# A change to a kernel

A Trainium2 kernel in Tile. Each change is traced through the code before it is run; then its result is given, and at the end why.

## The inputs

From the reference program:

~~~python
D_MODEL = 1024
BATCH = 1
SEQ = 512
DEPTH = 1
CTX_LEN = 256
GRID_W = 64
N_HEADS = 8
HEAD_DIM = 64
D_ATT = N_HEADS * HEAD_DIM
WIN_ROWS_MAX = 8
WIN_COLS = 16
D_CONV = 512
CONV_WIDTH = 31
N_GROUPS = 4
EXPERTS_PER_GROUP = 8
N_EXPERTS = N_GROUPS * EXPERTS_PER_GROUP
TOP_K_IN_GROUP = 2
D_EXPERT = 512
MOE_BLOCK = 128
NORM_EPS = 1e-6
NEG_INF = -1e30
Q0 = 0
K0 = Q0 + D_ATT
V0 = K0 + D_ATT
GLU0 = V0 + D_ATT
GA0 = GLU0 + 2 * D_CONV
GB0 = GA0 + D_MODEL
D_IN = GB0 + D_MODEL
CHUNK = 64
Q_BLOCK = 2 * CHUNK
N_FOX_HEADS = 8
N_SB_HEADS = 8
FOX_WIDTH = N_FOX_HEADS * HEAD_DIM
SB_WIDTH = N_SB_HEADS * HEAD_DIM
MIX_WIDTH = FOX_WIDTH + SB_WIDTH
IN_COLS = 3 * FOX_WIDTH + N_FOX_HEADS + 3 * SB_WIDTH
PEER_HEADS = 8
PEER_N_KEYS = 128
PEER_N_EXPERTS = PEER_N_KEYS * PEER_N_KEYS
PEER_TOPK = 16
PEER_D_KEY = 256
PEER_HALF = PEER_D_KEY // 2
PEER_TOKEN_BLOCK = 128
N_MOD = 6
EPS = 1e-6
_drawn_inputs = setup_inputs
def setup_inputs(seed=0):
    out = dict(first_inputs(seed))
    for name, value in second_inputs(seed + 1).items():
        if name != "x":
            out[name + "_2"] = value
    return out
def setup_inputs(seed=0):
    import zlib
    import numpy as np
    out = dict(_drawn_inputs(seed))
    spreads = {}
    factors = {'b_mod': 3.417,
     'norm_mix': 6.575,
     'rpb': 8.0,
     'conv_b': 7.935,
     'conv_ln_g': 7.16,
     'conv_ln_b': 8.0,
     'norm_ffn': 3.116,
     'b_router_group': 6.872,
     'b_router_expert': 8.0}
    for name, (base, spread) in spreads.items():
        noise = np.random.default_rng([zlib.crc32(name.encode()), seed]).standard_normal(out[name].shape)
        drawn = base * np.exp(spread * noise) if base else spread * noise
        out[name] = __import__('jax').numpy.asarray(drawn.astype(out[name].dtype))
    for name, factor in factors.items():
        out[name] = (out[name] * factor).astype(out[name].dtype)
    return out
~~~

## The kernel

This version passes the check below. Parts that the changes do not touch are left out, as marked.

~~~python
import itertools
from contextlib import ExitStack
import numpy as np
import concourse.bass as bass
import concourse.tile as tile
from concourse import mybir
from concourse.bass import ds
F32 = mybir.dt.float32
F32R = mybir.dt.float32r
BF = mybir.dt.bfloat16
I32 = mybir.dt.int32
U32 = mybir.dt.uint32
# ... lines 13 to 16 left out
T = 512
D = 1024
KD = 8
# ... lines 20 to 65 left out
class Loader:
# ... lines 67 to 77 left out
    def add(self, key, ap, pools=("A",)):
        self.units.append((key, ap, pools))
    def pump(self):
        while self.next < len(self.units):
            key, ap, allowed = self.units[self.next]
# ... lines 83 to 93 left out
            self.live[key] = e
            self.next += 1
    def has(self, key):
        return key in self.live
    def get(self, key):
        return self.live[key][0]
    def free(self, key):
        self.live.pop(key)[1] = False
        for _, _, fifo in self.pools.values():
# ... lines 103 to 105 left out
class Splitter:
# ... lines 107 to 112 left out
    def add_cols(self, key, k, parts, only=None):
        n = UNIT // k // parts
        for i in range(parts) if only is None else (only,):
            self.todo.append((key, k, 0, k, i * n, (i + 1) * n, i == parts - 1))
    def add_rows(self, key, k, parts, only=None):
        n = k // parts
        for i in range(parts) if only is None else (only,):
            self.todo.append((key, k, i * n, (i + 1) * n, 0, UNIT // k, i == parts - 1))
# ... lines 121 to 126 left out
    def pump(self, limit):
        while self.todo and len(self.ready) < limit:
            if self.todo[0] is None:
                return
            key, k, k0, k1, lo, hi, last = self.todo[0]
            if self.pool is None or not self.ld.has(key):
                return
            self.todo.pop(0)
            v = self.ld.get(key).rearrange("p (k n) -> p k n", k=k)[:, k0:k1, lo:hi]
            H = self.pool.tile([128, k1 - k0, hi - lo], F32R, name="wH", tag="wH", bufs=self.ahead + 1)
            L = self.pool.tile([128, k1 - k0, hi - lo], F32R, name="wL", tag="wL", bufs=self.ahead + 1)
            self.kern.split(H, L, v, self.low)
            if last:
                self.ld.free(key)
            self.ready.append((key, H, L))
    def get(self, key, pump=True):
        self.pump(1)
        k, H, L = self.ready.pop(0)
        assert k == key, (k, key)
# ... lines 146 to 148 left out
class Fill:
    def __init__(self, gens, total):
        self.g = itertools.chain.from_iterable(gens)
        self.left = total
        self.credit = 0.0
    def run(self, us):
        self.credit += us
        while self.credit > 0:
            c = next(self.g, None)
            if c is None:
                self.left = 0.0
                self.credit = 0.0
                return
            self.credit -= c
            self.left -= c
    def finish(self):
        self.run(1e9)
class Kern:
# ... lines 167 to 189 left out
    def split(self, H, L, x, low="v"):
        self.nc.scalar.copy(H, x)
        (self.nc.vector if low == "v" else self.nc.gpsimd).tensor_tensor(out=L, in0=x, in1=H, op=OP.subtract)
    def mm3(self, ps, a, b, start, stop, skip=False):
        te = self.nc.tensor
        te.matmul(ps, a[0], b[0], start=start, stop=False, skip_group_check=skip)
        te.matmul(ps, a[0], b[1], start=False, stop=False, skip_group_check=skip)
        te.matmul(ps, a[1], b[0], start=False, stop=stop, skip_group_check=skip)
# ... lines 198 to 213 left out
    def rms(self, ps_pool, sm, x, n):
        nc = self.nc
        ss = ps_pool.tile([128, n], F32, name="ss", tag="st", bufs=1)
        for k in range(KD):
            sq = sm.tile([128, n * 128], F32, name="sq", tag="sq", bufs=2)
            nc.scalar.activation(sq, x[:, k], AF.Square)
            for j in range(n):
                nc.tensor.matmul(ss[:, j:j + 1], sq[:, j * 128:(j + 1) * 128], self.c("ones")[:, 0:1],
# ... lines 222 to 224 left out
    def modulated(self, sm, x, bc, n, a, sh, H, L, hf=None):
# ... lines 226 to 232 left out
        for k in range(KD):
            t = sm.tile([128, n * 128], F32, name="mt", tag="sq", bufs=2)
# ... lines 235 to 275 left out
    def plan(self):
# ... lines 277 to 282 left out
        if "b1" in on:
# ... lines 284 to 290 left out
            for u in range(6, 10):
                ld.add(("in", u), ap["w_in"][u])
                sp.add_cols(("in", u), 8, 2)
                for _ in range(4):
# ... lines 295 to 343 left out
        if "peer" in on:
            seen = set()
            for s in self.peer_plan():
# ... lines 347 to 350 left out
                key = ({"q": "wq", "d": "d", "u": "u"}[s[0]], i)
                if key not in seen:
                    seen.add(key)
                    ld.add(key, ap[{"q": "w_q", "d": "t_dn", "u": "t_up"}[s[0]]][i])
                if s[0] == "q":
                    sp.add_cols(key, 8, 2, half)
                else:
                    sp.add_rows(key, 16 if s[0] == "d" else 2, 2, half)
# ... lines 359 to 366 left out
    def mod_unit(self, which, u, ps, sm):
# ... lines 368 to 377 left out
        sb = sm.tile([128, 256], F32, name="modsb", tag="modsb", bufs=2)
        nc.scalar.copy(sb, pt[:, :256])
        self.mod_pend = (which, u, sb)
    def mod_flush(self, ps, pt=None):
# ... lines 382 to 384 left out
        which, u, sb = self.mod_pend
# ... lines 386 to 389 left out
        for h in range(2):
            nc.tensor.matmul(pm[:, h, :], sb[:, h * 128:(h + 1) * 128], self.c("msel"), start=True, stop=True)
# ... lines 392 to 397 left out
                                    in1=self.p("b_ada")[:, 2 * u:2 * u + 2], op=OP.add)
    def mul_cols(self, out, g, sc):
        self.nc.vector.scalar_tensor_tensor(out, sc, 1.0, g, op0=OP.add, op1=OP.mult)
    def debug_start(self):
        nc = self.nc
        with ExitStack() as es:
            ps = es.enter_context(self.tc.tile_pool(name="psd", bufs=1, space=PSUM))
            sm = es.enter_context(self.tc.tile_pool(name="smd", bufs=1))
            self.mod_start(sm)
            for u in range(24):
                self.mod_unit("m1", u, ps, sm)
            for u in range(24):
                self.mod_unit("m2", u, ps, sm)
            self.mod_flush(ps)
        self.xT = self.xp.tile([128, KD, T], F32, name="xT", tag="xT")
        nc.scalar.dma_start(out=self.xT, in_=self.ap["x_dbg"])
    def do_b1(self):
        nc, tc, ap = self.nc, self.tc, self.ap
        with ExitStack() as es:
            hp = es.enter_context(tc.tile_pool(name="h", bufs=1))
            sm = es.enter_context(tc.tile_pool(name="sm", bufs=1))
            self.mod_start(sm)
            wp = es.enter_context(tc.tile_pool(name="w", bufs=1))
            self.sp.use(wp)
            ap_ = es.enter_context(tc.tile_pool(name="att", bufs=1))
            hH = hp.tile([128, KD, T], F32R, name="hH", tag="hH")
            hL = hp.tile([128, KD, T], F32R, name="hL", tag="hL")
            x = self.xp.tile([128, KD, T], F32, name="xT", tag="xT")
            for k in range(2):
                nc.scalar.dma_start(out=x[:, 4 * k:4 * k + 4], in_=ap["x"][:, 4 * k:4 * k + 4])
            with ExitStack() as qs:
                qkv = qs.enter_context(tc.tile_pool(name="qkv", bufs=1))
                qT = qkv.tile([128, 4, T], F32, name="qT")
                kT = qkv.tile([128, 4, T + CTX], F32, name="kT")
                v = qkv.tile([128, 6, 512], F32, name="v")
                with tc.tile_pool(name="hc", bufs=1) as hcp, tc.tile_pool(name="ps1", bufs=1, space=PSUM) as ps:
                    cx = ap_.tile([128, KD, CTX], F32, name="cx", tag="u")
                    nc.scalar.dma_start(out=cx, in_=ap["ctx"])
                    hcH = ap_.tile([128, KD, CTX], F32R, name="hcH", tag="attH")
                    hcL = ap_.tile([128, KD, CTX], F32R, name="hcL", tag="attL")
                    bc = self.rms(ps, sm, x, 4)
                    rb = hcp.tile([128, T], F32, name="rb")
                    nc.scalar.copy(rb, bc)
                    bc = self.rms(ps, sm, cx, 2)
                    rbc = hcp.tile([128, CTX], F32, name="rbc")
                    nc.scalar.copy(rbc, bc)
                    for u in range(8):
                        self.mod_unit("m1", u, ps, sm)
                    self.mod_flush(ps)
                    self.mul_cols(self.amul, self.p("norm_mix"), self.mod1[:, 8:16, 0])
                    self.mul_cols(self.amulc, self.p("norm_mix"), self.mod1[:, 8:16, 1])
                    self.modulated(sm, x, rb, 4, self.amul, self.mod1[:, 0:8, 0], hH, hL)
                    for m in range(8):
                        if m == 2:
                            self.modulated(sm, cx, rbc, 2, self.amulc, self.mod1[:, 0:8, 1], hcH, hcL)
                        H, L = self.sp.get(("in", m // 2))
                        pt = ps.tile([128, T], F32, name="pt", tag="mm", bufs=2)
                        for k in range(KD):
                            self.mm3(pt, (H[:, k], L[:, k]), (hH[:, k], hL[:, k]), k == 0, k == KD - 1)
                        if m < 4:
                            nc.scalar.mul(qT[:, m], pt, 0.125)
                        else:
                            pc = ps.tile([128, CTX], F32, name="pc", tag="mod", bufs=1)
                            for k in range(KD):
                                self.mm3(pc, (H[:, k], L[:, k]), (hcH[:, k], hcL[:, k]), k == 0, k == KD - 1)
                            nc.scalar.copy(kT[:, m - 4, :T], pt)
                            nc.scalar.copy(kT[:, m - 4, T:], pc)
                    for _ in self.value_steps(("in", 4), ps, (hH, hL), v, (hcH, hcL), "mm"):
                        pass
                u_t = ap_.tile([128, 4, T + 30], F32, name="u", tag="u")
                attH = ap_.tile([128, 4, T], F32R, name="attH", tag="attH")
                attL = ap_.tile([128, 4, T], F32R, name="attL", tag="attL")
# ... lines 470 to 482 stand in the diff
                    for k in range(8):
                        H, L = w[k // 4]
                        self.mm3(pv[:, j - j0], (s[0][:, k, o:o + 128], s[1][:, k, o:o + 128]),
                                 (H[:, k % 4], L[:, k % 4]), k == 0 and j == j0, k == 7, skip=True)
                        if k % 2:
                            yield 0.66
                self.evac(v[:, j0:j0 + 2, u * 256:(u + 1) * 256], pv)
    def dmaj_steps(self, key, h, ps, out, kn=8, tag="fl", pump=True):
        H, L = self.sp.get(key, pump)
        pt = ps.tile([128, T], F32, name="pt", tag=tag, bufs=2)
        for k in range(kn):
            self.mm3(pt, (H[:, k], L[:, k]), (h[0][:, k], h[1][:, k]), k == 0, k == kn - 1)
            yield 0.66
        out(pt)
    def dmaj(self, key, h, ps, kn=8):
        H, L = self.sp.get(key)
        pt = ps.tile([128, T], F32, name="pt", tag="mm", bufs=2)
        for k in range(kn):
            self.mm3(pt, (H[:, k], L[:, k]), (h[0][:, k], h[1][:, k]), k == 0, k == kn - 1)
        return pt
    def attention1(self, hH, hL, qT, kT, v, u_t, attH, attL, wp, sm):
        nc, tc, ap = self.nc, self.tc, self.ap
        with tc.tile_pool(name="a1", bufs=1) as a1, tc.tile_pool(name="ps2", bufs=1, space=PSUM) as ps:
            def glu(m):
                pt = self.dmaj(("in", 6 + m // 2), (hH, hL), ps)
                if m < 4:
                    nc.scalar.copy(u_t[:, m, 15:15 + T], pt)
                else:
                    sg = sm.tile([128, T], F32, name="sg", tag="sq", bufs=2)
                    nc.scalar.activation(sg, pt, AF.Sigmoid)
                    nc.vector.tensor_tensor(out=u_t[:, m - 4, 15:15 + T], in0=u_t[:, m - 4, 15:15 + T],
                                            in1=sg, op=OP.mult)
            fill = []
            m = 8
            for g in range(8):
                fill.append(lambda g=g: glu(g))
                for _ in range(2):
                    fill.append(lambda m=m: self.mod_unit("m1", m, ps, sm))
                    m += 1
            for m in range(8):
                fill.append(lambda m=m: self.mod_unit("m2", m, ps, sm))
            bias = self.xp.tile([128, 4, 14, 64], F32, name="bias", tag="xT")
            def load_bias(h):
                nc.gpsimd.dma_start(out=bias[:, h % 4], in_=ap["rpbx"][h])
                nc.gpsimd.tensor_tensor(out=bias[:, h % 4], in0=bias[:, h % 4],
                                        in1=self.c("band").unsqueeze(1).to_broadcast([128, 14, 64]), op=OP.add)
            def scores(hp, i):
                loc = [ps.tile([128, T], F32, name=f"loc{s}", tag=f"loc{s}") for s in range(2)]
                cxs = [ps.tile([128, CTX], F32, name=f"cxs{s}", tag=f"cxs{s}") for s in range(2)]
                q = [qT[64 * s:64 * s + 64, hp, i * 128:(i + 1) * 128] for s in range(2)]
                for s in range(2):
                    nc.tensor.matmul(loc[s], q[s], kT[64 * s:64 * s + 64, hp, :T], start=True, stop=True)
                for s in range(2):
                    nc.tensor.matmul(cxs[s], q[s], kT[64 * s:64 * s + 64, hp, T:], start=True, stop=True)
                off = 6 - 2 * i
                res = []
                m1 = a1.tile([128, 8], F32, name="m1", tag="m1", bufs=2)
                for s in range(2):
                    nc.vector.tensor_reduce(out=m1[:, 2 + s:3 + s], in_=cxs[s], axis=AX.X, op=OP.max)
                    P = a1.tile([128, T + CTX], F32, name="P", tag="P", bufs=4)
                    nc.vector.tensor_tensor_reduce(
                        out=P[:, :T], in0=loc[s],
                        in1=bias[:, (2 * hp + s) % 4].rearrange("p b c -> p (b c)")[:, off * 64:(off + 8) * 64],
                        scale=1.0, scalar=-3e38, op0=OP.add, op1=OP.max, accum_out=m1[:, s:s + 1])
                    nc.vector.tensor_scalar(m1[:, 4 + s:5 + s], m1[:, s:s + 1], m1[:, 2 + s:3 + s], -1.0,
                                            op0=OP.max, op1=OP.mult)
                    s1 = a1.tile([128, 4], F32, name="s1", tag="s1", bufs=4)
                    nc.scalar.activation(P[:, T:], cxs[s], AF.Exp, bias=m1[:, 4 + s:5 + s], accum_out=s1[:, 1:2])
                    nc.scalar.activation(P[:, :T], P[:, :T], AF.Exp, bias=m1[:, 4 + s:5 + s], accum_out=s1[:, 0:1])
                    res.append((P, s1))
                return res
# ... lines 554 to 569 left out
            def pv(hp, i, PTs):
                if i == 0:
                    pvs[hp] = ps.tile([128, T], F32, name="pv", tag="pv")
# ... lines 573 to 585 left out
            nf = len(fill)
            done = 0
            pend = None
            for n, (hp, i) in enumerate(steps):
# ... lines 590 to 595 left out
                while done < mid:
                    fill[done]()
                    done += 1
                PTs = turn(hp, i, Ps)
                while done < goal:
                    fill[done]()
                    done += 1
                pv(hp, i, PTs)
    def merge(self, hp, hH, hL, u_t, attH, attL, ap_, wp, sm):
        nc, tc, ap = self.nc, self.tc, self.ap
        with tc.tile_pool(name="mg", bufs=1) as mg, tc.tile_pool(name="ps3", bufs=1, space=PSUM) as ps:
# ... lines 607 to 623 left out
            def step(n):
                for _ in range(n):
                    next(conv, None)
            m2 = 8
            h = (hH, hL)
# ... lines 629 to 645 left out
            for _ in conv:
                pass
# ... lines 648 to 667 left out
            for k in range(4):
# ... lines 669 to 671 left out
                self.split(yH[:, k], yL[:, k], y[:, k])
            zH = hp.tile([128, KD, T], F32R, name="zH", tag="hH")
            zL = hp.tile([128, KD, T], F32R, name="zL", tag="hL")
            for m in range(8):
# ... lines 676 to 678 left out
                self.split(zH[:, m], zL[:, m], gB[:, m])
# ... lines 680 to 684 left out
    def do_moe(self):
        nc, tc, ap, ld = self.nc, self.tc, self.ap, self.ld
        x = self.xT
        with ExitStack() as es:
            mp = es.enter_context(tc.tile_pool(name="moe", bufs=1))
            hH = mp.tile([128, 4, D], F32R, name="htH")
            hL = mp.tile([128, 4, D], F32R, name="htL")
# ... lines 692 to 698 left out
            with tc.tile_pool(name="rt", bufs=1) as rp, tc.tile_pool(name="psr", bufs=1, space=PSUM) as ps:
# ... lines 700 to 703 left out
                for j in range(4):
                    for c in range(2):
# ... lines 706 to 709 left out
                        self.split(hH[:, j, o], hL[:, j, o], t1.rearrange("p a b -> p (a b)"))
            with ExitStack() as e2:
# ... lines 712 to 716 left out
                for quad in range(8):
                    xg = self.dispatch(wk, ps, hH, hL, lambda j, k: slot[:, k, j, quad:quad + 1], 256)
# ... lines 719 to 727 left out
            self.overflow(mp, hH, hL, over, orow, grow, blk)
# ... lines 729 to 833 left out
    def dispatch(self, wk, ps, hH, hL, slot, n):
# ... lines 835 to 842 left out
        for k0 in range(0, KD, g):
            pt = ps.tile([128, g, n], F32, name="pd", tag="pd", bufs=2)
            for k in range(k0, k0 + g):
                for j in range(4):
                    for i, h in enumerate((hH, hL)):
# ... lines 848 to 916 left out
    def overflow(self, mp, hH, hL, over, orow, grow, blk):
# ... lines 918 to 920 left out
        with tc.tile_pool(name="ov", bufs=1) as wk, tc.tile_pool(name="pso", bufs=1, space=PSUM) as ps:
            with tc.For_i(0, nov, 1) as i:
# ... lines 923 to 930 left out
                wd = [load("w_ed", u).rearrange("p (k n) -> p k n", k=2) for u in range(2)]
                xg = self.dispatch(wk, ps, hH, hL, lambda j, k: over[:, k, j:j + 1], CAP)
                PT = wk.tile([128, 1, T], F32R, name="PT", tag="PT")
                gs = self.turned(wk, PT[:, 0], orow, grow, self.c("pcol")[:, 0:1], CAP)
                gu = []
                for w in (wg, wu):
                    pt = ps.tile([128, 512], F32, name="gu", tag="gu", bufs=2)
                    gu.append(pt)
                    for k in range(KD):
                        nc.tensor.matmul(pt[:CAP], xg[:, k], w[k // 4][:, k % 4], start=k == 0, stop=k == KD - 1)
                a = self.swiglu(wk, gu[0], gu[1], CAP)
                tp = ps.tile([128, 4, CAP], F32, name="tp", tag="pd", bufs=2)
                for f in range(4):
                    nc.tensor.transpose(tp[:, f], a[:CAP, f * 128:(f + 1) * 128], self.c("ident")[:CAP, :CAP])
                aT = wk.tile([128, 4, CAP], F32, name="aT", tag="aT")
                nc.vector.tensor_copy(aT, tp)
                Y = [ps.tile([128, 512], F32, name=f"Y{h}", tag=f"Y{h}") for h in range(2)]
                for f in range(4):
                    for h in range(2):
                        nc.tensor.matmul(Y[h][:CAP], aT[:, f], wd[f // 2][:, f % 2, h * 512:(h + 1) * 512],
                                         start=f == 0, stop=f == 3)
                yH = wk.tile([128, 1, D], F32R, name="yH")
                yL = wk.tile([128, 1, D], F32R, name="yL")
                self.y_parts(Y, CAP, gs, yH[:, 0], yL[:, 0])
                self.combine(ps, yH, yL, PT, 1, CAP)
                nc.vector.tensor_scalar(over, over, -float(CAP), None, op0=OP.add)
                nc.vector.tensor_scalar(orow, orow, -float(CAP), None, op0=OP.add)
    def rstd_ln(self, r, ss, scale, bias):
        self.nc.scalar.activation(r, ss, AF.Ln, scale=scale, bias=bias)
        self.nc.scalar.activation(r, r, AF.Exp, scale=-0.5)
    def norm_twice(self, ps, sm):
        nc, x = self.nc, self.xT
        V = nc.vector
        g = self.p("final_norm")
        og = sm.tile([128, KD, 2], F32, name="og")
        V.memset(og, 1.0)
        V.tensor_tensor(out=og[:, :, 1], in0=g, in1=g, op=OP.mult)
        ss = ps.tile([128, 4, 2], F32, name="ss", tag="st", bufs=1)
        for k in range(KD):
            sq = sm.tile([128, T], F32, name="sq", tag="sq", bufs=2)
            if k % 2:
                V.tensor_tensor(out=sq, in0=x[:, k], in1=x[:, k], op=OP.mult)
            else:
                nc.scalar.activation(sq, x[:, k], AF.Square)
            for j in range(4):
                nc.tensor.matmul(ss[:, j], sq[:, j * 128:(j + 1) * 128], og[:, k],
                                 start=(k == 0 and j == 0), stop=(k == KD - 1 and j == 3), skip_group_check=True)
        r1, r2, t = [sm.tile([128, 4], F32, name=n) for n in ("r1", "r2", "rt")]
        self.rstd_ln(r1, ss[:, :, 0], 1.0 / D, self.eps)
        V.tensor_tensor(out=t, in0=r1, in1=r1, op=OP.mult)
        V.tensor_tensor(out=t, in0=ss[:, :, 1], in1=t, op=OP.mult)
        self.rstd_ln(r2, t, 1.0 / D, self.eps)
        V.tensor_tensor(out=r2, in0=r1, in1=r2, op=OP.mult)
        both = ps.tile([128, T], F32, name="both", tag="bc", bufs=2)
        self.row_bcast(both, r2, 4)
        first = ps.tile([128, T], F32, name="first", tag="bc", bufs=2)
        self.row_bcast(first, r1, 4)
        return first, both
    def do_att2(self):
        nc, tc = self.nc, self.tc
        x = self.xT
        V = nc.vector
        nc.scalar.preload_act_table_set("natural_log_exp_and_others")
        self.mul_cols(self.amul, self.p("g_mix2"), self.mod2[:, 8:16])
        V.tensor_tensor(out=self.amul, in0=self.amul, in1=self.p("final_norm"), op=OP.mult)
        with ExitStack() as es:
            hp = es.enter_context(tc.tile_pool(name="h2", bufs=1))
            sm = es.enter_context(tc.tile_pool(name="sm2", bufs=1))
            self.sp.ahead = 2
            self.sp.use(es.enter_context(tc.tile_pool(name="w2", bufs=1)))
            qkv = es.enter_context(tc.tile_pool(name="qkv2", bufs=1))
# ... lines 1002 to 1011 stand in the diff
                    first, both = self.norm_twice(ps, sm)
                    self.modulated(sm, x, both, 4, self.amul, self.mod2[:, 0:8], hH, hL)
                    wait = [lambda k=k: V.scalar_tensor_tensor(x[:, k], x[:, k], self.p("final_norm")[:, k:k + 1],
                                                               first, op0=OP.mult, op1=OP.mult) for k in range(KD)]
                    decay = self.decays(ps, sm, h, Fb)
                    for m in range(8):
                        def out(pt):
                            if m < 4:
                                nc.scalar.mul(fq[:, m], pt, 0.125)
                            else:
                                nc.scalar.copy(fk[:, m - 4], pt)
                        if m == 0:
                            for _ in itertools.zip_longest(*(
                                    self.dmaj_steps(("in2", 0), h, ps,
                                                    lambda pt, m=m: nc.scalar.mul(fq[:, m], pt, 0.125), pump=m == 0)
                                    for m in range(2))):
                                pass
                        elif m > 1:
                            for _ in self.dmaj_steps(("in2", m // 2), h, ps, out):
                                pass
                        next(decay, None)
                        wait.pop(0)()
                    for _ in self.value_steps(("in2", 4), ps, h, fv):
                        next(decay, None)
# ... lines 1036 to 1048 stand in the diff
                    nc.vector.scalar_tensor_tensor(x[:, m], pt, self.mod2[:, 16 + m:17 + m], x[:, m],
                                                   op0=OP.mult, op1=OP.add)
        self.sp.ahead = 1
        self.sp.pool = None
    def decays(self, ps, sm, h, Fb):
        nc = self.nc
        V = nc.vector
        wf = self.p("w_f").rearrange("p (k n) -> p k n", k=8)
        wH = sm.tile([128, 8, 8], F32R, name="wfH")
        wL = sm.tile([128, 8, 8], F32R, name="wfL")
        self.split(wH, wL, wf)
        yield
        lf = ps.tile([128, 4, 8], F32, name="lf", tag="st", bufs=1)
        for j in range(4):
            o = slice(j * 128, (j + 1) * 128)
            for k in range(KD):
                self.mm3(lf[:, j], (h[0][:, k, o], h[1][:, k, o]), (wH[:, k], wL[:, k]), k == 0, k == KD - 1)
        z, e, logf = [sm.tile([128, 4, 8], F32, name=n) for n in ("fz", "fe", "logf")]
        V.tensor_tensor(out=z, in0=lf, in1=self.p("b_fg").unsqueeze(1).to_broadcast([128, 4, 8]), op=OP.add)
        V.scalar_tensor_tensor(e, z, -1.0, z, op0=OP.mult, op1=OP.min)
        nc.scalar.activation(e, e, AF.Exp)
        nc.scalar.activation(e, e, AF.Ln, bias=1.0)
        V.scalar_tensor_tensor(logf, z, 0.0, e, op0=OP.min, op1=OP.subtract)
        yield
        p = ps.tile([128, T], F32, name="fc", tag="st", bufs=1)
        for j in range(4):
            nc.tensor.matmul(p[:8, j * 128:], logf[:, j], self.c("triones")[:, :T - j * 128], start=j == 0, stop=j == 3,
                             skip_group_check=True)
        F = sm.tile([8, T], F32, name="F")
        nc.scalar.mul(F, p[:8], -1.0)
        yield
        for hd in range(8):
            p = ps.tile([128, T], F32, name="fb", tag="bc", bufs=2)
            nc.tensor.matmul(p, self.c("ident")[:8, hd:hd + 1].to_broadcast([8, 128]), F, start=True, stop=True)
            V.tensor_copy(Fb[:, hd], p)
            yield
    def head_norm(self, ps, sm, pv, fo, g, out, ssum=None):
        nc = self.nc
        V = nc.vector
        sq = sm.tile([128, T], F32, name="sq", tag="sq", bufs=2)
        nc.scalar.activation(sq, pv, AF.Square)
        V.tensor_copy(fo, pv)
        yield
        st = ps.tile([128, T], F32, name="st", tag="st", bufs=1)
        for j in range(4):
            nc.tensor.matmul(st[:, 2 * j:2 * j + 2], sq[:, j * 128:(j + 1) * 128], self.c("hsel"),
                             start=True, stop=True)
        r = sm.tile([128, 8], F32, name="rstd", tag="rstd", bufs=2)
        if ssum is None:
            self.rstd_ln(r, st[:, :8], 1.0 / 64, self.eps)
        else:
            V.scalar_tensor_tensor(r, ssum, EPS, ssum, op0=OP.mult, op1=OP.mult)
            V.scalar_tensor_tensor(r, st[:, :8], 1.0 / 64, r, op0=OP.mult, op1=OP.add)
            self.rstd_ln(r, r, 1.0, 0.0)
        yield
# ... lines 1104 to 1110 stand in the diff
        V.tensor_copy(negu, self.c("negu"))
        def proj(m):
# ... lines 1113 to 1119 stand in the diff
            S = [ps.tile([128, T], F32, name=f"S{s}", tag=f"S{s}") for s in range(2)]
            for s in range(2):
                nc.tensor.matmul(S[s][:, i * 128:n], self.idb, negu, start=True, stop=False, skip_group_check=True)
            for s in range(2):
                nc.tensor.matmul(S[s][:, :n], fq[64 * s:64 * s + 64, hp, i * 128:n], fk[64 * s:64 * s + 64, hp, :n],
                                 start=False, stop=True, skip_group_check=True)
            res = []
            for s in range(2):
                P = fx.tile([128, T], F32, name="P", tag="P", bufs=2)
                m = fx.tile([128, 1], F32, name="m", tag="m", bufs=4)
                V.tensor_tensor_reduce(out=P[:, :n], in0=S[s][:, :n], in1=Fb[:, 2 * hp + s, :n], scale=-1.0,
                                       scalar=3e38, op0=OP.add, op1=OP.min, accum_out=m)
                nc.scalar.activation(P[:, :n], P[:, :n], AF.Exp, bias=m, scale=-1.0, accum_out=ssum[:, hp, i, s:s + 1])
                res.append(P)
            return res
        def turn(hp, i, Ps):
            PTs = []
            for P in Ps:
                t1 = ps.tile([128, 4, 128], F32, name="t1", tag="tr", bufs=2)
                for c in range(i + 1):
                    nc.tensor.transpose(t1[:, c], P[:, c * 128:(c + 1) * 128], self.c("ident"))
                PT = fx.tile([128, 4, 128], F32, name="PT", tag="PT", bufs=3)
                PTs.append(PT)
                self.evac(PT[:, :i + 1], t1[:, :i + 1])
            return PTs
        pvs = {}
        def pv(hp, i, PTs):
            if i == 0:
                pvs[hp] = ps.tile([128, T], F32, name="pv", tag="pv")
            p = pvs[hp]
            for c in range(i + 1):
                for s in range(2):
                    hd = 2 * hp + s
                    nc.tensor.matmul(p[64 * s:64 * s + 64, i * 128:(i + 1) * 128], fv[:, c, hd * 64:(hd + 1) * 64],
                                     PTs[s][:, c], start=c == 0, stop=c == i, skip_group_check=True)
        norm = iter(())
        pend = None
        for n, (hp, i) in enumerate((hp, i) for hp in range(4) for i in range(4)):
            Ps = scores(hp, i)
            if pend:
                pv(*pend)
                if pend[1] == 3:
                    q = pend[0]
                    norm = self.head_norm(ps, sm, pvs[q], fq[:, q], self.p("g_fox"), fq[:, q],
                                          ssum[:, q].rearrange("p i s -> p (i s)"))
                    next(norm)
            fill.run(fill.left / (16 - n))
            next(norm, None)
            pend = (hp, i, turn(hp, i, Ps))
        fill.finish()
        pv(*pend)
# ... lines 1171 to 1177 stand in the diff
        V.tensor_copy(ltri, self.c("ltri"))
        nones = sb.tile([128, 128], F32R, name="nones")
        V.tensor_scalar(nones, self.c("ones"), -1.0, None, op0=OP.mult)
        negl = sb.tile([128, 128], BF, name="negl")
        V.tensor_copy(negl, self.c("negl"))
        units = {0: ((1, 0, 1, 128), (0, 128, 0, 256)), 2: [(j, j * 128, 2, 128) for j in range(3)],
                 3: [(j, j * 128, 3, 128) for j in range(4)]}
        width = {0: 384, 2: 384, 3: 512}
        diag = {0: (0, 128), 2: (256,), 3: (384,)}
        later = {0: ((0, 256, 1),), 2: ((256, 0, 2), (128, 0, 1)), 3: ((384, 0, 3), (256, 0, 2), (128, 0, 1))}
        Z, X, A = {}, {}, {}
        def scores(u):
            hp, b = u
            n = width[b]
            z = Z[u] = ps.tile([128, 2, 512], F32, name="z", tag="z", bufs=3)
            for j, o, qb, w in units[b]:
                for s in range(2):
                    r = slice(64 * s, 64 * s + 64)
                    nc.tensor.matmul(z[:, s, o:o + w], k[r, hp, j * 128:(j + 1) * 128], q[r, hp, qb * 128:qb * 128 + w],
                                     start=o == 0, stop=False, skip_group_check=True)
            for s in range(2):
                for o in diag[b]:
                    nc.tensor.matmul(z[:, s, o:o + 128], self.idb, negl, start=False, stop=True, skip_group_check=True)
            sp = sb.tile([128, 2, 512], F32, name="sp", tag="sp", bufs=4)
            H = sb.tile([128, 2, 512], F32R, name="H", tag="H", bufs=3)
            L = sb.tile([128, 2, 512], F32R, name="L", tag="L", bufs=3)
            zn, spn, Hn, Ln = z[:, :, :n], sp[:, :, :n], H[:, :, :n], L[:, :, :n]
            V.tensor_scalar(spn, zn, 80.0, None, op0=OP.min)
            nc.scalar.activation(spn, spn, AF.Exp)
            nc.scalar.activation(spn, spn, AF.Ln, bias=1.0)
            V.tensor_tensor(out=spn, in0=zn, in1=spn, op=OP.max)
            V.tensor_copy(Hn, spn)
            V.tensor_tensor(out=Ln, in0=spn, in1=Hn, op=OP.subtract)
            X[u] = (H, L, sp)
        def rest(u):
            z = Z.pop(u)
            n = width[u[1]]
            H, L, a = X.pop(u)
            for s in range(2):
                for x in (H, L):
                    nc.tensor.matmul(z[:, s, :n], ltri, x[:, s, :n], start=False, stop=False, skip_group_check=True)
                    for i, o, m in later[u[1]]:
                        nc.tensor.matmul(z[:, s, o:o + 128 * m].rearrange("p (m q) -> p m q", m=m), nones,
                                         x[:, s, i:i + 128].unsqueeze(1).to_broadcast([128, m, 128]), start=False,
                                         stop=x is L and m == 1, skip_group_check=True)
            nc.scalar.activation(a[:, :, :n], z[:, :, :n], AF.Exp)
            A[u] = a
        pvs = {}
        def pv(u):
            hp, b = u
            a = A.pop(u)
            if b == 0:
                pvs[hp] = ps.tile([128, T], F32, name="pv", tag="pv")
            for n, (j, o, qb, w) in enumerate(reversed(units[b])):
                for s in range(2):
                    hd = 2 * hp + s
                    nc.tensor.matmul(pvs[hp][64 * s:64 * s + 64, qb * 128:qb * 128 + w], v[:, j, hd * 64:(hd + 1) * 64],
                                     a[:, s, o:o + w], start=n == 0, stop=n == len(units[b]) - 1,
                                     skip_group_check=True)
        def norm(hp):
            fo = sb.tile([128, T], F32, name="fo", tag="fo")
            for _ in self.head_norm(ps, sm, pvs[hp], fo, self.p("g_sb"), fo):
                yield
            self.split(mH[:, 4 + hp], mL[:, 4 + hp], fo)
        seq = [(hp, b) for hp in range(4) for b in (0, 2, 3)]
# ... lines 1243 to 1249 stand in the diff
                rest(seq[n])
            next(nrm, None)
            if n > 0:
                u = seq[n - 1]
                if u[1] == 0:
                    for _ in nrm:
                        pass
                pv(u)
                if u[1] == 3:
                    nrm = norm(u[0])
# ... lines 1260 to 1265 stand in the diff
        for m in range(16):
            seq.append(("q", m))
            if m >= 2:
                for _ in range({14: 4, 15: 14}.get(m, 2)):
                    seq.append(("d", c))
                    c += 1
        seq.append(("mark",))
        while c < SPILL:
            seq.append(("d", c))
            c += 1
        seq.append(("mark",))
        seq.append(("d", SPILL))
        for c in range(SPILL, 128):
            if c < 127:
                seq.append(("d", c + 1))
            seq.append(("u", c))
        for c in range(SPILL):
            seq.append(("u", c))
        return seq
    def do_peer(self):
        nc, tc, ap = self.nc, self.tc, self.ap
        x = self.xT
        V = nc.vector
        ND = 384
        JG = 3
        seq = self.peer_plan()
        self.mul_cols(self.amul, self.p("g_ffn2"), self.mod2[:, 32:40])
        with ExitStack() as es:
            dp = es.enter_context(tc.tile_pool(name="pd", bufs=1, space=bass.MemoryType.DRAM))
            xs = dp.tile([128, KD, T], F32, name="xs")
            gd = dp.tile([3, 128, 128, 128], F32, name="gd")
            sd = dp.tile([SPILL, 128, ND], F32, name="sd")
            pp = es.enter_context(tc.tile_pool(name="pp", bufs=1))
            hH = pp.tile([128, KD, T], F32R, name="hH")
            hL = pp.tile([128, KD, T], F32R, name="hL")
            ht = pp.tile([128, D], F32, name="ht")
            idx = pp.tile([128, 128], I32, name="idx")
            gate = pp.tile([128, 128], F32, name="gate")
            S = pp.tile([128, 128], F32, name="S")
            cl = [pp.tile([128, ND], F32, name=n) for n in ("c1", "c2", "cg")]
            def score_steps(c, ps, pool, out):
                H, L = self.sp.get(("d", c // 2))
                pt = ps.tile([128, ND], F32, name="pS", tag="pS", bufs=2)
                for k in range(KD):
                    self.mm3(pt, (H[:, k], L[:, k]), (hH[:, k, :ND], hL[:, k, :ND]), k == 0, k == KD - 1)
                    if k < KD - 1:
                        yield
                g = pool.tile([128, ND], F32, name="gS", tag="gS", bufs=3)
                nc.scalar.activation(g, pt, AF.Gelu)
                out(g)
                yield
            def score(c, ps, pool):
                r = []
                for _ in score_steps(c, ps, pool, r.append):
                    pass
                return r[0]
            def spill_steps(c, ps, pool):
                return score_steps(c, ps, pool, lambda g: nc.sync.dma_start(out=sd[c], in_=g))
            def spill(c, ps, pool):
                for _ in spill_steps(c, ps, pool):
                    pass
            with ExitStack() as e2:
                rt = e2.enter_context(tc.tile_pool(name="rt2", bufs=1))
                i1, i2, gt = [rt.tile([128, 4, 128], F32, name=n) for n in ("i1", "i2", "gt")]
                with ExitStack() as e3:
                    sm = e3.enter_context(tc.tile_pool(name="sm3", bufs=1))
                    self.sp.use(e3.enter_context(tc.tile_pool(name="w3", bufs=1)))
                    ps = e3.enter_context(tc.tile_pool(name="ps8", bufs=1, space=PSUM))
                    sk = sm.tile([128, 16, 128], F32, name="skeys")
                    nc.scalar.dma_start(out=sk, in_=ap["skeys"].rearrange("p (m n) -> p m n", m=16))
                    hf = sm.tile([128, KD, T], F32, name="hf")
                    bc = self.rms(ps, sm, x, 4)
                    self.modulated(sm, x, bc, 4, self.amul, self.mod2[:, 24:32], hH, hL, hf)
# ... lines 1339 to 1347 left out
                    while True:
# ... lines 1349 to 1358 left out
                        pt = self.dmaj(("wq", m // 2), (hH, hL), ps)
# ... lines 1360 to 1362 left out
                        for j in range(4):
                            nc.tensor.matmul(s4[:, j], q[:, j * 128:(j + 1) * 128], sk[:, m], start=True, stop=True)
# ... lines 1365 to 1380 left out
            with ExitStack() as e3:
# ... lines 1382 to 1425 left out
                for _ in steps:
                    pass
            with ExitStack() as e3:
# ... lines 1429 to 1448 left out
                def prep(n):
# ... lines 1450 to 1457 left out
                    self.split(AH, AL, A)
                    return AH, AL
                nxt = prep(0)
                for n, c in enumerate(order):
# ... lines 1462 to 1464 left out
                    H, L = self.sp.get(("u", c // 2))
# ... lines 1466 to 1475 left out
                for _ in G:
                    pass
# ... lines 1478 to 1489 left out
        with tc.tile_pool(name="f2", bufs=1) as sm, tc.tile_pool(name="psg", bufs=1, space=PSUM) as ps:
# ... lines 1491 to 1717 left out
~~~

## The check

Each version is built for the chip and then run in the instruction-level simulator with its race detector on. The run must end, and the outputs must be finite and agree with the reference within bounds. A version can fail by a data race, a semaphore race, a deadlock, NaN or inf, wrong values, a read of memory that it has not written, or a refusal by the build. The simulator fills memory that was never written with NaN and refuses most reads of bytes that still belong to an earlier tile. Tile gives a tile its slot at its first write; tiles of one tag take their slots in the order in which the code first writes them, while other ready work may be reordered; a deadlock over slots is found when the kernel is built.

## Change 1, to the kernel above

~~~diff
--- before.py
+++ after.py
@@ -470,13 +470,13 @@
                 nc.gpsimd.memset(u_t, 0.0)
                 self.attention1(hH, hL, qT, kT, v, u_t, attH, attL, wp, sm)
             self.merge(hp, hH, hL, u_t, attH, attL, ap_, wp, sm)
-    def value_steps(self, key, ps, h, v, hc=None, tag="fl"):
+    def value_steps(self, key, ps, h, v, hc=None, tag="fl", bufs=2, wide=256):
         n = 6 if hc is not None else 4
         for u in range(2):
             k0 = (key[0], key[1] + u)
             w = [self.sp.get(k0), self.sp.get(k0, pump=False)]
             for j0 in range(0, n, 2):
-                pv = ps.tile([128, 2, 256], F32, name="pvv", tag=tag, bufs=2)
+                pv = ps.tile([128, 2, wide], F32, name="pvv", tag=tag, bufs=bufs)[:, :, :256]
                 for j in range(j0, j0 + 2):
                     s = h if j < 4 else hc
                     o = (j % 4) * 128
@@ -1002,10 +1002,10 @@
             hH = hp.tile([128, KD, T], F32R, name="hH", tag="hH")
             hL = hp.tile([128, KD, T], F32R, name="hL", tag="hL")
             h = (hH, hL)
-            sq, sk, sv = [qkv.tile([128, 4, T], F32, name=n) for n in ("sq", "sk", "sv")]
+            sq, sk, sv, fq = [qkv.tile([128, 4, T], F32, name=n) for n in ("sq", "sk", "sv", "fq")]
             with ExitStack() as e2:
                 fx = e2.enter_context(tc.tile_pool(name="fx", bufs=1))
-                fq, fk, fv = [fx.tile([128, 4, T], F32, name=n) for n in ("fq", "fk", "fv")]
+                fk, fv = [fx.tile([128, 4, T], F32, name=n) for n in ("fk", "fv")]
                 Fb = fx.tile([128, 8, T], F32, name="Fb")
                 with tc.tile_pool(name="ps4", bufs=1, space=PSUM) as ps:
                     self.sp.pump(3)
@@ -1036,13 +1036,9 @@
                     for _ in decay:
                         pass
                 with tc.tile_pool(name="ps5", bufs=1, space=PSUM) as ps:
-                    self.fox(fx, ps, sm, h, fq, fk, fv, Fb, sq, sk, sv)
-                mH = hp.tile([128, KD, T], F32R, name="mH", tag="hH")
-                mL = hp.tile([128, KD, T], F32R, name="mL", tag="hL")
-                for m in range(4):
-                    self.split(mH[:, m], mL[:, m], fq[:, m])
+                    self.fox(fx, ps, sm, h, fq, fk, fv, Fb, sq, sk)
             with tc.tile_pool(name="sb", bufs=1) as sb, tc.tile_pool(name="ps6", bufs=1, space=PSUM) as ps:
-                self.stick(sb, ps, sm, sq, sk, sv, mH, mL)
+                mH, mL = self.stick(hp, sb, ps, sm, h, sq, sk, sv, fq)
             with tc.tile_pool(name="ps7", bufs=1, space=PSUM) as ps:
                 for m in range(8):
                     pt = self.dmaj(("out2", m // 2), (mH, mL), ps)
@@ -1104,7 +1100,7 @@
         self.row_bcast(st, r, 4, 2)
         V.scalar_tensor_tensor(out, fo, g, st, op0=OP.mult, op1=OP.mult)
         yield
-    def fox(self, fx, ps, sm, h, fq, fk, fv, Fb, sq, sk, sv):
+    def fox(self, fx, ps, sm, h, fq, fk, fv, Fb, sq, sk):
         nc = self.nc
         V = nc.vector
         negu = fx.tile([128, 128], BF, name="negu")
@@ -1113,7 +1109,7 @@
             if m < 4:
                 return self.dmaj_steps(("in2", 6 + m // 2), h, ps, lambda pt: nc.scalar.mul(sq[:, m], pt, 0.125))
             return self.dmaj_steps(("in2", 6 + m // 2), h, ps, lambda pt: nc.scalar.copy(sk[:, m - 4], pt))
-        fill = Fill([proj(m) for m in range(8)] + [self.value_steps(("in2", 10), ps, h, sv)], 12 * 8 * 0.66)
+        fill = Fill([proj(m) for m in range(8)], 8 * 8 * 0.66)
         ssum = fx.tile([128, 4, 4, 2], F32, name="ssum")
         def scores(hp, i):
             n = 128 * (i + 1)
@@ -1171,7 +1167,7 @@
         for _ in self.head_norm(ps, sm, pvs[3], fq[:, 3], self.p("g_fox"), fq[:, 3],
                                 ssum[:, 3].rearrange("p i s -> p (i s)")):
             pass
-    def stick(self, sb, ps, sm, q, k, v, mH, mL):
+    def stick(self, hp, sb, ps, sm, h, q, k, v, fox):
         nc = self.nc
         V = nc.vector
         ltri = sb.tile([128, 128], F32R, name="ltri")
@@ -1243,7 +1239,13 @@
         nrm = iter(())
         scores(seq[0])
         scores(seq[1])
+        for _ in self.value_steps(("in2", 10), ps, h, v, None, "z", 3, 512):
+            pass
+        mH = hp.tile([128, KD, T], F32R, name="mH", tag="hH")
+        mL = hp.tile([128, KD, T], F32R, name="mL", tag="hL")
         for n in range(13):
+            if 4 <= n < 8:
+                self.split(mH[:, n - 4], mL[:, n - 4], fox[:, n - 4])
             if n + 2 < 12:
                 scores(seq[n + 2])
             if n < 12:
@@ -1260,6 +1262,7 @@
                     next(nrm)
         for _ in nrm:
             pass
+        return mH, mL
     def peer_plan(self):
         seq = []
         c = 0
~~~

### Trace

1. Hunks in order.
- `value_steps` gains `bufs=2, wide=256`. Its PSUM tile becomes `[128, 2, wide]`, sliced to `[:, :, :256]`.
- `fq` moves from pool `fx` to pool `qkv`, 8 KiB per partition, and outlives `fx`.
- The `mH`/`mL` tiles and the four splits of `fq` leave the span after `fox`. `stick` takes `hp`, `h`, `fq` and returns `mH, mL`.
- `fox` loses `sv` and the value projection in its `Fill`; the total goes from 12*8*0.66 to 8*8*0.66.
- `stick` runs `value_steps(("in2", 10), ps, h, v, None, "z", 3, 512)` after `scores(seq[0])` and `scores(seq[1])`, then makes `mH`/`mL` on tags `hH`/`hL` and splits `fox[:, n-4]` at n = 4..7.

2. PSUM space in `ps6`. `z` is [128, 2, 512] F32, 4 KiB, two banks, three slots: 6 banks. `pv` takes one and `st` one, 8 in all. The new value tile has tag `z`, bufs 3 and the same [128, 2, 512] shape, so the total stays 8. The space closes.

3. SBUF space. Before, the `fx` span held fq, fk, fv (24576), Fb (16384), P (4096), PT (6144), negu 256, ssum 128 and the small `m` slots, near 51.7 KB. After, the `sb` span holds fq 8192, sp 16384, H 12288, L 12288, fo 2048, ltri 512, nones 512, negl 256 = 52480 bytes. Against the old peak this is growth of under 1 KiB. The constant pools are not printed, so a total cannot be formed; growth is small.

4. Slots of tag `z`: can they lock? `scores((0,0))` takes one and `scores((0,2))` a second; both stay live until `rest`, which comes later in the code. The first value tile takes the third. `self.evac(v[...], pv)` is its last reader, after which that slot is free. n = 4, so j0 = 0, 2 and u = 0, 1: four value tiles, each waiting only for the previous one's evacuation, since slots come from the free pool. No value tile needs `rest`. After the fourth, `scores(seq[2])` at n = 0 takes the same slot. No cycle.

5. Weights. The unit order was 6..9 by `proj`, then 10 and 11 by the values. It still is: `fill.finish()` drains the projections within `fox`, then `stick` asks for ("in2", 10), with `k0` moving to 11. The assertion in `get` sees the same order. `self.sp.ahead = 2` still holds, so bufs is 3, as for the ("in2", 4) values, and the two parts of one unit are held at once.

6. `mH` on tag `hH`. It is first written after the value matmuls read `hH`. The first write in code order is `norm(0)`'s split or the split at n = 4. `norm((0))` is made at n = 3 when `u = seq[2] = (0, 3)`, and one `next(nrm)` follows. Either way the readers of hH come before in the code and need nothing of mH. At n = 4..7, columns 0..3 are written, and all four `norm` generators write 4..7. Every one of the eight slices is written before `dmaj(("out2", ...))`. `fq` was finished by the last `head_norm` in `fox`, and pool `qkv` is still open. These close.

7. `v` in `stick`. `sv` is written by `evac` for j0 = 0 and 2, u = 0 and 1: rows 0..3, columns 0..511. The first reader is `pv(u)` at n = 1, later in the code. All bytes are written, under the same tile. Scalar or vector evacuation of a [128, 2, 256] strided PSUM view into an SBUF view is a legal operand.

8. Accumulation flags of the value tile. The line is `k == 0 and j == j0` for `start`, with `skip=True`. With wide = 256 a tile is 2*256*4 = 2048 bytes, one bank. The start at j = j0 clears bits over the whole bank, so j0+1's first matmul finds clear bits and overwrites. With wide = 512, `pv[:, 0]` is at byte 0 and `pv[:, 1]` at byte 2048: the next bank. What clears that bank's bits?

9. By hand, u = 0, j0 = 0. For j = 0, k = 0, `mm3` issues with start=True into `pv[:, 0]`, first bank. For j = 1, k = 0, start is False, as `j == j0` is false; `mm3`'s other two matmuls always have start=False. So no matmul of the tile ever starts on the second bank. The Trainium skill's PSUM page says that a start clears only the 2 KiB bank of its own output, and that a matmul without it adds wherever the bit is set. For this first tile the bank was used by tiles of `ps5`, which left bits and finite data, so values of the fox part are probably added.

10. Second tile, u = 0, j0 = 2. If it takes the slot just freed, the second bank's columns 0..255 had their bits set by the first tile's j = 1 matmuls. The j = 3 sum is then added on top of the j = 1 values. If it took another slot instead, that one held a `z`, whose matmuls also set those bits. u = 1, j0 = 0 and the last, u = 1, j0 = 2, pile up further: odd rows j = 1 and 3 of `sv` are wrong in each case. `skip=True` switches off the group check, so that check is not expected to object.

11. Does `z` itself suffer afterwards? In `scores`, `start=o == 0` is issued for each s. Block 0 has (0, 128, 0, 256) and (1, 0, 1, 128) with o = 0 first; block 2 and 3 start with o = 0. Both banks get a start, so z is sound. That contrast confirms that only the value tile lacks one.

12. Effect. `v[:, j, ...]` for j = 1, 3 feeds `pvs[hp]`, then `head_norm`, the output projection and x. The stale terms are of the same order as the values or larger. The stale contents are finite, as they come from scores or projections, so NaN is unlikely. Whether the simulator treats the add onto an earlier tile's bytes as a refused read is not shown; within the reused bank it would be an ordinary accumulation.

13. Weighing. The missing start on the second bank holds on every schedule and gives finite wrong sums. A refusal of the accumulate as a stale read ranks second, an SBUF overflow from under 1 KiB of growth third. The forecast is wrong values.

Verdict before the run: it gives wrong values (chance of passing: 4 in 100).

### Result

The version read memory that it had not written, or went out of bounds.

~~~text
RuntimeError: Attempt to read data for psum tensor pvv_9143 (id: 573) accessed memory that's potentially conflicting with
  - pt_8987 (line 492, 
~~~

## Trying a fix

Step 9 of the trace found this fault. `pvv_9143` is the value tile of tag `z`; `pt_8987`, line 492, is a `dmaj_steps` tile of `ps5` in the same PSUM bytes. The unstarted add reads them. The message is cut after "line 492,". Each bank needs its own start.

~~~diff
--- before.py
+++ after.py
@@ -484,5 +484,5 @@
                         H, L = w[k // 4]
                         self.mm3(pv[:, j - j0], (s[0][:, k, o:o + 128], s[1][:, k, o:o + 128]),
-                                 (H[:, k % 4], L[:, k % 4]), k == 0 and j == j0, k == 7, skip=True)
+                                 (H[:, k % 4], L[:, k % 4]), k == 0 and (j == j0 or wide > 256), k == 7, skip=True)
                         if k % 2:
                             yield 0.66
~~~

With `wide` at 512 the two halves lie in different banks, so each first matmul clears its own bank and overwrites, and no sum is lost. With `wide` at 256 both halves share one bank and still get a single start. No tile or byte is added. The remaining risks are the SBUF growth of step 3 and the left-out slot uses around `hH`; both look small beside the fault closed here. Chance of passing: 91 in 100.

The patched version passed the check.

The run confirms that the missing start on the second bank was the fault and that no further one lay behind it in this check; the patched version was not run on a chip. The patch cures the fault, adds no order and keeps all of the change. A value tile still spans two banks. Packing both halves into the first bank of the `z` slot would let the old start line serve, and is another place to mend.

## Why change 1 failed

The PSUM page of the Trainium skill limits a start to the 2 KiB bank of its own output, so every bank in which a tile's matmuls begin a sum needs a start of its own, unless, on trn2, its region is first set to zero and the matmuls there all go without a start. Before the change `wide` was in effect 256: both halves lay in one bank, and the single start at `j == j0` covered them.

A chip would be harmed too (not run): the page has such a matmul add to old data with no error, so rows 1 and 3 of `sv` would be wrong.

The trace in hindsight. The cause was reached in steps 8 and 9, but the forecast kind of failure was wrong. Step 9 already had the first value tile's second bank holding data and bits left from `ps5`. An accumulate there is a read of bytes that belong to an earlier tile, which the check says the simulator refuses, and which it meets before any output is compared.

Step 12 left this open: "Whether the simulator treats the add onto an earlier tile's bytes as a refused read is not shown". It then argued from "within the reused bank", which fits no value tile: each is a new tile, so what its slot still holds belongs to an earlier one. The start term `k == 0 and j == j0`, the pool `ps6` opened after `ps5` and the check's own sentence were enough to rank the refusal first; step 13 put it second.

Step 6 names `norm(0)`'s split as a possible first write of `mH`. That generator is made at n = 3, as step 6 says, after `pv(u)` with u = seq[2] = (0, 3). Its split comes only at n = 4, when `for _ in nrm` drains it, after the split of `fox[:, 0]`, so the latter is the first write. Nothing failed there.

To carry over. When a PSUM tile comes to span more than one bank, check that each bank in which a sum begins gets its own start or holds zeros of this tile; a first accumulate into a bank with neither reads the previous tile's bytes where the written bits are still set, and the simulator refuses that before values are compared.
